# A change to a kernel

A Trainium2 kernel in raw Bass. Each change is traced through the code before it is run; then its result is given, and at the end why.

## The inputs

From the reference program:

~~~python
D_MODEL = 1024
BATCH = 1
SEQ = 256
DEPTH = 1
HEAD_DIM = 64
N_FOX_HEADS = 8
N_DSA_HEADS = 8
N_IDX_HEADS = 4
IDX_DIM = 64
TOPK_MAX = 256
Q_BLOCK = 128
N_BUCKETS = 32
MAX_DISTANCE = 128
D_FF = 4 * D_MODEL
EPS = 1e-6
FOX_W = N_FOX_HEADS * HEAD_DIM
DSA_W = N_DSA_HEADS * HEAD_DIM
SPLIT_SIZES = [
    FOX_W, FOX_W, FOX_W,
    N_FOX_HEADS,
    DSA_W, DSA_W, DSA_W,
    N_IDX_HEADS * IDX_DIM,
    IDX_DIM,
    N_IDX_HEADS,
    D_MODEL, D_MODEL,
]
D_IN = int(sum(SPLIT_SIZES))
SPLIT_POINTS = [int(v) for v in np.cumsum(SPLIT_SIZES)[:-1]]
DEPTH_2 = 2
N_MIXERS = 3
D_FF_2 = 2816
LN_EPS = 1e-5
DEEPNORM_ALPHA = (2 * DEPTH_2) ** 0.25
DEEPNORM_BETA = (8 * DEPTH_2) ** -0.25
A_HEADS = 8
A_HEAD_DIM = D_MODEL // A_HEADS
MOBA_BLOCK = 256
MOBA_TOPK = 3
MOBA_Q_CHUNK = 32
REL_BUCKETS = 32
REL_MAX_EXACT = REL_BUCKETS // 2
REL_MAX_DIST = 128
POOL_WINDOWS = (2, 4, 8, 16)
POOL_GROUP = D_MODEL // len(POOL_WINDOWS)
C_HEADS = 4
C_HEAD_DIM = D_MODEL // C_HEADS
def setup_inputs(seed=0):
    out = dict(first_inputs(seed))
    for name, value in second_inputs(seed + 1).items():
        if name != "x":
            out[name + "_2"] = value
    return out
def setup_inputs(seed=0):
    import zlib
    import numpy as np
    out = dict(_drawn_inputs(seed))
    spreads = {}
    factors = {'g_norm1': 4.212,
     'b_forget': 6.509,
     'g_norm2': 4.159,
     'g_final': 8.031,
     'rel_bias_2': 5.203}
    for name, (base, spread) in spreads.items():
        noise = np.random.default_rng([zlib.crc32(name.encode()), seed]).standard_normal(out[name].shape)
        drawn = base * np.exp(spread * noise) if base else spread * noise
        out[name] = __import__('jax').numpy.asarray(drawn.astype(out[name].dtype))
    for name, factor in factors.items():
        out[name] = (out[name] * factor).astype(out[name].dtype)
    return out
~~~

## The kernel

This version passes the check below. Parts that the changes do not touch are left out, as marked.

~~~python
from contextlib import ExitStack
import numpy as np
import concourse.bass as bass
from concourse import mybir
P = 128
TOK = 2
D = 1024
KT = D // P
HALF = 512
F32 = mybir.dt.float32
F32R = mybir.dt.float32r
ALU = mybir.AluOpType
# ... lines 13 to 16 left out
NF = 8
DH = 64
NI = 4
TOPK = 64
# ... lines 21 to 23 left out
OFF_I = OFF_D + 3 * DSA
N_I = NI * DH + DH + NI
# ... lines 26 to 29 left out
GC = 256
NB = 32
MH = 8
ALPHA = 4 ** 0.25
EPS = 1e-6
LN_EPS = 1e-5
# ... lines 36 to 42 stand in the diff
    units = []
    def add(name, kind, width, kts):
        units.append((name, kind, width, kts))
    add(("misc",), "wide", MISC, KT)
    for n in ("qd", "kd", "vd", "qf", "kf", "vf"):
        add((n,), "wide", HALF, KT)
# ... lines 49 to 54 left out
    for part in range(2):
# ... lines 56 to 75 left out
    for g in range(2):
        add(("bin", g), "deep", D, 4)
    add(("grp",), "deep", HALF, 4)
    for g in range(2):
        add(("bout", g), "deep", D, 4)
    ffn(3)
    return units
# ... lines 83 to 89 stand in the diff
    keys.extend([("qi", 0), ("qi", 1), ("qd", 0), ("F",), ("qd", 1), ("kd", 0), ("kd", 1),
# ... lines 91 to 99 stand in the diff
        chain(("f", f))
    ffn(0)
    keys.append(("tab", 1))
    keys.extend(("moba", c, t) for c in (0, 2, 1, 3) for t in range(TOK))
    chain("my")
    chain("c3")
# ... lines 106 to 112 left out
TURN = psum_turns()
# ... lines 114 to 136 left out
def build(nc, t, out):
    with ExitStack() as ctx:
# ... lines 139 to 142 left out
        def sem(name):
            return ctx.enter_context(nc.semaphore(name))
# ... lines 145 to 152 left out
        X = sb("X", [P, TOK, D])
        Z = sb("Z", [P, TOK, D])
        ROWS = sb("ROWS", [P, 2, D])
        TAB = sb("TAB", [P, 8, TABW])
        ADA = sb("ADA", [P, 4, D])
        PIECE = sb("PIECE", [P, 2, D])
        TMP = sb("TMP", [P, 2, HALF])
        TG = sb("TG", [P, TOK, HALF])
        PR = sb("PR", [P, 2, REV])
        PT = sb("PT", [P, 2, REV])
        SELM = sb("SELM", [P, REV], F32R)
# ... lines 164 to 167 left out
        ONES = sb("ONES", [P, P])
        CM = sb("CM", [P, TABW])
        FT = sb("FT", [NF, 256])
        FTN = sb("FTN", [NF, 256])
        REL = sb("REL", [64, 8])
        CC = sb("CC", [P, KT])
        BF = sb("BF", [P, NF])
# ... lines 175 to 177 left out
        M8 = sb("M8", [P, 8])
        ST = sb("ST", [P, TOK, 12])
        MV = sb("MV", [P, TOK, 2])
        VAR = sb("VAR", [P, TOK])
        RS = sb("RS", [P, TOK])
# ... lines 183 to 186 left out
        ONEHOT = sb("ONEHOT", [NB + 1, REV])
        def over(name, shape, at):
            return nc.alloc_sbuf_tensor_at(name, shape, F32, offset=hid_at + at)
        WADA = over("WADA", [P, 4, 2 * D], 0)
# ... lines 191 to 200 left out
        REVROW = PR[0:8, 1, :]
# ... lines 202 to 206 left out
        Y = [[bank(f"Y{i}{h}") for h in range(2)] for i in range(TOK)]
# ... lines 208 to 219 left out
        tmp_v = sem("tmp_v")
# ... lines 221 to 236 left out
        sel_done = sem("sel_done")
# ... lines 238 to 242 left out
        rs_done = sem("rs_done")
        v_seq = sem("v_seq")
        s_seq = sem("s_seq")
# ... lines 246 to 251 stand in the diff
        piece_used = sem("piece_used")
        in_brow = sem("in_brow")
        in_rows = sem("in_rows")
        rev_out = sem("rev_out")
        in_tab = sem("in_tab")
        uu_done = sem("uu_done")
        in_pool = sem("in_pool")
        out_ready = sem("out_ready")
        out_done = sem("out_done")
        block = ctx.enter_context(nc.Block())
        def taps(u, tile_end):
            _, _, width, kts = UNITS[u]
# ... lines 264 to 267 left out
        for u, (name, kind, _, _) in enumerate(UNITS):
# ... lines 269 to 283 left out
        def emptied(b):
            return tr_free[b % 2], b // 2 + 1
# ... lines 286 to 295 left out
        def _(sp):
            gu, dn = t["ffn_w_gu_2"], t["ffn_w_down_2"]
            def src(name):
                k = name[0]
                i, j = (name[1] // 2, name[1] % 2) if k in ("gu", "dn") else (0, 0)
                return {
# ... lines 302 to 306 left out
                    "wout": lambda: (t["w_out"], 0), "up": lambda: (t["w_mlp1"], name[1] * HALF),
                    "down": lambda: (t["w_mlp2"], 0), "gu": lambda: (gu[i, j], name[2] * GC),
                    "dn": lambda: (dn[i, j], 0), "moba": lambda: (t["a_w_in_2"][0], name[1] * HALF),
# ... lines 310 to 319 stand in the diff
            for u, (name, kind, width, kts) in enumerate(UNITS):
                for half in range(2):
                    if u:
                        sp.wait_ge(wl_done, 4 * u - 2 + 2 * half)
                    n = width * kts // 2
                    dst = RAW[:, half, 0:n]
                    if name[0] == "misc":
                        w = t["w_in"].rearrange("(k p) n -> p k n", p=P)[:, 4 * half:4 * half + 4, :]
                        d = dst.rearrange("p (k n) -> p k n", k=4)
                        parts = [(d[:, :, 0:N_I], w[:, :, OFF_I:OFF_I + N_I]),
                                 (d[:, :, N_I:MISC], w[:, :, OFF_F:OFF_F + NF])]
                    elif name[0] == "grp":
                        w = t["b_w_group_2"][0]
                        parts = [(dst[:, 512 * g:512 * g + 512].rearrange("p (k n) -> p k n", k=2),
                                  w[2 * half + g].rearrange("(k p) n -> p k n", p=P)) for g in range(2)]
                    elif name[0] == "gu":
# ... lines 336 to 338 left out
                        parts = [(d[:, :, g, :], w[:, :, g * DFF2 + c:g * DFF2 + c + GC]) for g in range(2)]
                    elif kind == "wide":
# ... lines 341 to 343 left out
                        parts = [(d[:, 2 * g:2 * g + 2, :],
                                  w[:, 4 * half + 2 * g:4 * half + 2 * g + 2, c:c + HALF]) for g in range(2)]
                    else:
                        m, _ = src(name)
# ... lines 348 to 350 left out
                        d = dst.rearrange("p (k n) -> p k n", n=D)
                        if kts == 4:
                            parts = [(d[:, g, :], w[:, k0 + g, :]) for g in range(2)]
                        else:
                            parts = [(d[:, 0, 512 * g:512 * g + 512], w[:, k0, 512 * g:512 * g + 512])
                                     for g in range(2)]
# ... lines 357 to 365 stand in the diff
            def step(ins):
# ... lines 367 to 380 stand in the diff
            step(gp.memset(IDENT[:, :], 0.0))
            step(gp.affine_select(out=IDENT[:, :], in_=IDENT[:, :], compare_op=ALU.not_equal, fill=1.0, base=0,
                                  pattern=[[-1, P]], channel_multiplier=1))
            step(gp.affine_select(out=TRI[:, :], in_=ONES[:, :], compare_op=ALU.is_ge, fill=0.0, base=0,
                                  pattern=[[1, P]], channel_multiplier=-1))
            step(gp.memset(CM[:, :], 0.0))
# ... lines 387 to 389 left out
            def table(n):
                gp.wait_ge(*emptied(TURN[("tab", n)]))
                gp.dma_start(REVD[n].rearrange("c h x -> h c x"),
                             REVROW[:, :].unsqueeze(1).to_broadcast([8, P, REV])).then_inc(rev_out, 16)
# ... lines 394 to 397 left out
            def rsqrt(n, eps):
                for tok in range(TOK):
                    gp.wait_ge(var_done, 2 * n + tok + 1)
                    step(gp.tensor_scalar(VAR[:, tok:tok + 1], VAR[:, tok:tok + 1], eps, 1.0, ALU.add, ALU.mult))
                    gp.tensor_tensor(RS[:, tok:tok + 1], VAR[:, tok:tok + 1], NHALF[:, :], ALU.pow
                                     ).then_inc(rs_done, 1)
                    gp.wait_ge(rs_done, 2 * n + tok + 1)
            rsqrt(0, EPS)
            table(0)
            gp.wait_ge(tmp_v, TMP_V[("h", 1, 1)])
            step(gp.memset(ADA[:, :, :], 0.0))
# ... lines 409 to 423 stand in the diff
                gp.dma_start(ROWS[:, 0, :], t["ln_g_2"][layer, j].partition_broadcast(P)).then_inc(in_rows, 16)
# ... lines 425 to 431 stand in the diff
            rsqrt(4, LN_EPS / ALPHA ** 2)
            rows("c3", 0, 2)
            rsqrt(5, LN_EPS / ALPHA ** 2)
            rows(("f", 1), 1, 0)
            gp.dma_start(ADA[:, 0, :], t["b_scale_2"][0].partition_broadcast(P)).then_inc(in_pool, 16)
# ... lines 437 to 444 left out
        def _(pe):
            def three(dst, ah, al, wh, wl, first, last):
                pe.matmul(dst, ah, wh, start=first, stop=False)
                pe.matmul(dst, ah, wl, start=False, stop=False)
                return pe.matmul(dst, al, wh, start=False, stop=last)
# ... lines 450 to 461 stand in the diff
                               k == 0, k == kts - 1)
                mm.then_inc(mm_done, 1)
            def deep(u, tok, ah, al, k0, first, last, product):
                kts = UNITS[u][3]
                ts = slice(tok * P, (tok + 1) * P)
                if first and DEEP.get(product):
# ... lines 468 to 476 left out
            def bank_of(key):
                b = TURN[key]
                if b >= 2:
                    pe.wait_ge(*emptied(b - 2))
                return TB[b % 2]
            def turn(key, blocks, source):
# ... lines 483 to 485 left out
                elif key in TMP_V:
                    pe.wait_ge(tmp_v, TMP_V[key])
# ... lines 488 to 495 left out
            def ready(key):
                pe.wait_ge(*emptied(TURN[key]))
            def score(a):
                kind, h = ITEMS[a]
                q, k, _, _, _ = item_views(a)
# ... lines 501 to 507 stand in the diff
                for lo, hi, ql, n in ((0, P, 0, P), (P, REV, P, 256)):
                    dst = SB[a % 2][:, lo:hi]
# ... lines 510 to 525 left out
            def values(a):
                _, _, v, _, dh = item_views(a)
# ... lines 528 to 535 left out
            def slot(a, first, end):
                if first < a <= end:
                    turn_probs(a - 1)
                if a < end:
# ... lines 540 to 546 stand in the diff
                dst = bank_of(("tab", n))
                pe.matmul(dst[0:8, 0:REV], REL[0:NB + 1, :], ONEHOT[:, :], start=True, stop=True
                          ).then_inc(tr_done, 1)
            def ada_sum(c, col):
                dst = bank_of(("ada", c))
# ... lines 552 to 578 stand in the diff
                    late = [((key, 1), n)]
                if u == 1:
# ... lines 581 to 602 left out
            for b in range(2):
                u = UNIT[("br", b)]
                for tok in range(TOK):
                    ready(("y", tok, b))
# ... lines 607 to 635 stand in the diff
            def down_phase(names, blocks, late, product, first, last, need):
                for i, (unit, k0) in enumerate(names):
                    u = UNIT[unit]
                    for tok in range(TOK):
                        ready(need[i] + (tok,))
                        deep(u, tok, HH, HL, k0, first and i == 0, last and i == len(names) - 1, product)
                        if tok == 0:
                            for k in late:
                                from_tmp(k, blocks)
                            late = []
            for part in range(2):
                g4 = range(4 * part, 4 * part + 4)
# ... lines 648 to 653 stand in the diff
                down_phase([(("dn", f, g), 4 * g) for g in range(4)], 2, late, f"f{f}", True, False,
                           [("gu", f, 2 * g + 1) for g in range(4)])
                late = up_phase([(("gu", f, c), ("gu", f, c)) for c in range(8, 11)], 2, None, X, [])
                down_phase([(("dn", f, 4), 0), (("dn", f, 5), 2)], 2, late, f"f{f}", False, True,
                           [("gu", f, 8), ("gu", f, 10)])
            ffn(0, "c2")
            chain_turns(("f", 0), 0, X)
            late = []
# ... lines 662 to 682 stand in the diff
                if i >= 3 and att < 2 * NF + 4:
                    slot(att, 2 * NF, 2 * NF + MH)
# ... lines 685 to 695 left out
            chain_turns("c3", 0, X)
            ffn(1, "c3")
            chain_turns(("f", 1), 0, X)
            ffn(2, ("f", 1))
# ... lines 700 to 711 stand in the diff
            for j in range(4):
                dst = bank_of(("pool", j))
# ... lines 714 to 720 left out
            for tok in range(TOK):
                ts = slice(tok * P, (tok + 1) * P)
                for g in range(4):
                    ready(("pool", g))
                    for k in range(2):
                        o = g * 512 + k * 256
                        quarters(u, tok, o + 256)
                        w = slice(o, o + 256)
                        mm = three(Y[tok][g // 2][:, (g % 2) * 256:(g % 2 + 1) * 256], HH[:, 2 * g + k, ts],
                                   HL[:, 2 * g + k, ts], WH[:, u % 2, w], WL[:, u % 2, w], k == 0, k == 1)
                mm.then_inc(mm_done, 1)
# ... lines 732 to 743 stand in the diff
        @block.scalar
        def _(act):
            seq = [0]
            def step(ins):
# ... lines 748 to 761 stand in the diff
                             ).then_inc(wh_done, 1)
            def high(key, dst, n):
                act.wait_ge(tr_done, TURN[key] + 1)
                act.copy(dst, TB[TURN[key] % 2][:, 0:n].rearrange("p (k n) -> p k n", n=dst.shape[2])
# ... lines 766 to 774 left out
            def taken(key, dst, n):
                act.wait_ge(tr_done, TURN[key] + 1)
                act.copy(dst, TB[TURN[key] % 2][:, 0:n].rearrange("p (k n) -> p k n", n=P)
                         ).then_inc(tr_free[TURN[key] % 2], 1)
            def index_in(tok):
                key = ("qi", tok)
                ts = slice(tok * P, (tok + 1) * P)
                act.wait_ge(tr_done, TURN[key] + 1)
                act.copy(QI[:, :, ts], TB[TURN[key] % 2][:, 0:2 * P].rearrange("p (a n) -> p a n", a=2))
                act.copy(KI[:, ts], TB[TURN[key] % 2][:, 2 * P:3 * P]).then_inc(tr_free[TURN[key] % 2], 1)
            def probs(a):
# ... lines 786 to 789 left out
                for tok, lo, hi in ((0, 0, P), (1, P, REV)):
                    ins = act.activation(PR[:, a % 2, lo:hi], z[:, lo:hi], ACT.Exp,
                                         bias=NM[:, a % 2, tok:tok + 1], accum_out=SM[:, a % 2, tok:tok + 1])
                ins.then_inc(p_done, 1)
            def probs_copy(a):
# ... lines 795 to 797 left out
                act.copy(PT[:, a % 2, :], PTB[:, 0:REV]).then_inc(pt_cp, 1)
            def outputs(a):
                _, _, _, y, dh = item_views(a)
# ... lines 801 to 805 left out
            def slot(a, first, end):
                if first < a <= end:
                    probs_copy(a - 1)
                if a < end:
# ... lines 810 to 817 stand in the diff
                name = UNITS[u][0]
                for tok in range(TOK):
# ... lines 820 to 881 left out
            def up_phase(names, nblk, func, chain, late):
                for i, (unit, key) in enumerate(names):
# ... lines 884 to 887 left out
                    for tok in range(TOK):
                        act.wait_ge(mm_done, 2 * u + tok + 1)
                        n = P * nblk
                        if TG_READ[key + (tok,)]:
                            act.wait_ge(tmp_v, TG_READ[key + (tok,)])
# ... lines 893 to 902 left out
            def down_phase(units, late, n):
                for i, unit in enumerate(units):
                    round_unit(UNIT[unit] + 1)
                    if i == 0:
                        for k, dst in late:
                            high(k, dst, n)
            for part in range(2):
                g4 = range(4 * part, 4 * part + 4)
# ... lines 911 to 961 left out
            for tok in range(TOK):
                act.wait_ge(mm_done, 2 * UNIT[("bin", 1)] + tok + 1)
                act.copy(UU[:, tok, 0:HALF], Y[tok][0][:, :])
                act.copy(UU[:, tok, HALF:D], Y[tok][1][:, :]).then_inc(uu_done, 1)
# ... lines 966 to 975 left out
        def _(ve):
            seq = [0]
            def step(ins):
                seq[0] += 1
                ins.then_inc(v_seq, 1)
                ve.wait_ge(v_seq, seq[0])
            def split_unit(u):
                if u >= len(UNITS):
                    return
                _, _, width, kts = UNITS[u]
                n = width * kts // 4
                for q in range(4):
                    ve.wait_ge(wh_done, 4 * u + q + 1)
                    o = slice(q * n, (q + 1) * n)
                    ve.tensor_tensor(WL[:, u % 2, o], RAW[:, q // 2, (q % 2) * n:(q % 2 + 1) * n],
                                     WH[:, u % 2, o].bitcast(F32), ALU.subtract).then_inc(wl_done, 1)
            def low(key, dst, hi, n):
                ve.wait_ge(th_done, SPLIT_NO[key])
                ve.tensor_tensor(dst, TB[TURN[key] % 2][:, 0:n].rearrange("p (k n) -> p k n", n=dst.shape[2]),
                                 hi.bitcast(F32), ALU.subtract).then_inc(tr_free[TURN[key] % 2], 1)
            def chain_low(name, tok):
                for h in range(2):
                    s = (slice(None), slice(4 * h, 4 * h + 4), slice(tok * P, (tok + 1) * P))
                    low((name, tok, h), AL[s], AH[s], HALF)
            def plain(key, dst, rows, n):
                ve.wait_ge(tr_done, TURN[key] + 1)
                ve.tensor_copy(dst, TB[TURN[key] % 2][0:rows, 0:n]).then_inc(tr_free[TURN[key] % 2], 1)
            def logits(a):
# ... lines 1004 to 1018 left out
                ve.tensor_reduce(NM[:, a % 2, 1:2], z[:, P:REV], AX.X, ALU.max, negate=True).then_inc(m_done, 1)
# ... lines 1020 to 1025 left out
            def stats(buf, tok, rms):
                for h in range(2):
                    ins = ve.bn_stats(ST[:, tok, 6 * h:6 * h + 6], buf[:, tok, h * HALF:(h + 1) * HALF])
                step(ins)
                ins = ve.bn_aggr(MV[:, tok, :], ST[:, tok, :])
                step(ins)
                if rms:
                    ins = ve.scalar_tensor_tensor(VAR[:, tok:tok + 1], MV[:, tok, 0:1], MV[:, tok, 0:1],
                                                  MV[:, tok, 1:2], ALU.mult, ALU.add)
                else:
# ... lines 1036 to 1084 stand in the diff
                    i = piece[0]
                    if i >= 32:
                        return
                    if i == 0:
                        ve.wait_ge(in_brow, 32)
                    ve.wait_ge(in_piece[i % 2], 16 * (i // 2 + 1))
                    dst = ADA[:, i // KT, :]
                    ve.scalar_tensor_tensor(dst, PIECE[:, i % 2, :], CC[:, i % KT:i % KT + 1], dst,
                                            ALU.mult, ALU.add).then_inc(piece_used, 1)
                    ve.wait_ge(piece_used, i + 1)
                    piece[0] += 1
            def forget_in(tok):
                ve.wait_ge(tmp_s, tok + 1)
                ve.tensor_scalar(WI[:, tok, :], UP[tok][:, 320:324], NI ** -0.5, None, ALU.mult)
                ve.tensor_tensor(LF[:, tok, 0, :], UP[tok][:, 324:332], BF[:, :], ALU.add).then_inc(lf_in, 1)
            def forget_out(tok):
# ... lines 1101 to 1107 stand in the diff
                    for tok, lo, hi in ((0, 0, P), (1, P, REV)):
                        r, w = PR[:, 0, lo:hi], WI[:, tok, h:h + 1]
                        if h == 0:
                            ins = ve.tensor_scalar(PR[:, 1, lo:hi], r, w, 0.0, ALU.mult, ALU.add)
                        else:
                            ins = ve.scalar_tensor_tensor(PR[:, 1, lo:hi], r, w, PR[:, 1, lo:hi],
# ... lines 1114 to 1126 stand in the diff
                if u == 0:
                    forget_in(0)
# ... lines 1129 to 1135 left out
                if u == 1:
                    ve.wait_ge(tr_done, TURN[("F",)] + 1)
# ... lines 1138 to 1149 stand in the diff
            for tok in range(TOK):
                chain_low("y", tok)
            ve.wait_ge(sig_done, TOK)
            for b in range(2):
                u = UNIT[("br", b)]
                split_unit(u + 1)
                for tok in range(TOK):
                    ve.wait_ge(mm_done, 2 * u + tok + 1)
                    for h in range(2):
                        g = SIG[:, tok, (1 - b) * D + h * HALF:(1 - b) * D + (h + 1) * HALF]
                        z = Z[:, tok, h * HALF:(h + 1) * HALF] if b == 0 else g
                        ins = ve.tensor_tensor(z, Y[tok][h][:, :], g, ALU.mult)
                    ins.then_inc(y_free[tok], 1)
                    ve.wait_ge(y_free[tok], b + 1)
                    for h in range(2 if b == 1 else 0):
                        s = slice(h * HALF, (h + 1) * HALF)
                        ve.tensor_tensor(Z[:, tok, s], Z[:, tok, s], SIG[:, tok, s], ALU.add).then_inc(tmp_v, 1)
# ... lines 1167 to 1176 stand in the diff
            def gated(u, tok, gate):
                ve.wait_ge(mm_done, 2 * u + tok + 1)
                for h in range(2):
                    s = slice(h * HALF, (h + 1) * HALF)
                    ins = ve.tensor_tensor(Z[:, tok, s], Y[tok][h][:, :], gate[:, s], ALU.mult)
                ins.then_inc(y_free[tok], 1)
                ve.wait_ge(y_free[tok], DEEP["wout" if gate is ADA_G1 else "mlp"] + 1)
                step(ve.tensor_tensor(X[:, tok, :], X[:, tok, :], Z[:, tok, :], ALU.add))
            ADA_G1 = ADA[:, 0, :]
            ADA_G2 = ADA[:, 3, :]
            for tok in range(TOK):
# ... lines 1188 to 1194 stand in the diff
                    if i == 0 and chain:
                        chain_low(chain, 1)
                    split_unit(u + 1)
                    n = P * nblk
                    for tok in range(TOK):
# ... lines 1200 to 1203 left out
                        ve.tensor_tensor(TMP[:, b % 2, 0:n], TG[:, tok, 0:n], other, ALU.mult).then_inc(tmp_v, 1)
# ... lines 1205 to 1208 left out
                        else:
                            k0 = key_kt(key)
# ... lines 1211 to 1231 stand in the diff
                    ve.wait_ge(mm_done, 2 * u + tok + 1)
                    for h in range(2):
                        s = slice(h * HALF, (h + 1) * HALF)
                        ins = ve.scalar_tensor_tensor(Z[:, tok, s], Y[tok][h][:, :], factor, X[:, tok, s],
                                                      ALU.mult, ALU.add)
                    ins.then_inc(y_free[tok], 1)
                    ve.wait_ge(y_free[tok], DEEP[product] + 1)
                    stats(Z, tok, False)
                    ve.wait_ge(in_rows, 48 + 32 * (rows + 1))
# ... lines 1241 to 1280 left out
            for tok in range(TOK):
                ve.wait_ge(mm_done, 2 * UNIT[("grp",)] + tok + 1)
                for h in range(2):
                    s = slice(h * HALF, (h + 1) * HALF)
                    ins = ve.tensor_tensor(Z[:, tok, s], Y[tok][h][:, :], ADA[:, 0, s], ALU.mult)
                    ins.then_inc(tmp_v, 1)
# ... lines 1287 to 1330 left out
~~~

## The check

Each version is built for the chip and then run in the instruction-level simulator with its race detector on. The run must end, and the outputs must be finite and agree with the reference within bounds. A version can fail by a data race, a semaphore race, a deadlock, NaN or inf, wrong values, a read of memory that it has not written, or a refusal by the build. The simulator fills memory that was never written with NaN and refuses most reads of bytes that still belong to an earlier tile.

## Change 1, to the kernel above

~~~diff
--- before.py
+++ after.py
@@ -36,7 +36,9 @@
 MASKED = -1e30
 TAKEN = -3e38
 WINDOWS = (2, 4, 8, 16)
-CONSTANTS = 9
+MODULATION = (2, 0, 1, 0, 3, 3, 3, 3, 3, 3, 3)
+PIECES = sum(MODULATION)
+CONSTANTS = 8
 REV = 384
 TABW = 256
 def weight_units():
@@ -83,7 +85,7 @@
 UNITS = weight_units()
 UNIT = {u[0]: i for i, u in enumerate(UNITS)}
 def psum_turns():
-    keys = [("tab", 0)] + [("ada", c) for c in range(4)]
+    keys = [("tab", 0)]
     def chain(n):
         keys.extend((n, t, h) for t in range(TOK) for h in range(2))
     chain("h")
@@ -91,9 +93,11 @@
                  ("qf", 0), ("qf", 1), ("kf", 0), ("kf", 1)])
     chain("y")
     chain("m")
-    keys.extend(("ada", c) for c in range(4, 12))
+    keys.extend(("ada", c) for c in range(4, 10))
     chain("c1")
-    keys.extend(("up", g, t) for g in range(8) for t in range(TOK))
+    keys.extend(("up", g, t) for g in range(4) for t in range(TOK))
+    keys.extend(("ada", c) for c in (10, 11))
+    keys.extend(("up", g, t) for g in range(4, 8) for t in range(TOK))
     chain("c2")
     def ffn(f):
         keys.extend(("gu", f, c, t) for c in range(11) for t in range(TOK))
@@ -246,6 +250,8 @@
         g_seq = sem("g_seq")
         in_x = sem("in_x")
         in_c = sem("in_c")
+        in_small = sem("in_small")
+        ada_done = sem("ada_done")
         in_wada = [sem(f"in_wada{i}") for i in range(4)]
         wada_used = sem("wada_used")
         in_piece = [sem("in_piece0"), sem("in_piece1")]
@@ -310,10 +316,13 @@
                     "aout": lambda: (t["a_w_out_2"][0], 0), "bin": lambda: (t["b_w_in_2"][0], 0),
                     "bout": lambda: (t["b_w_out_2"][0], 0),
                 }[k]()
-            sp.dma_start(X[:, :, :], t["x"][0].rearrange("(a p) n -> p a n", p=P)).then_inc(in_x, 16)
+            sp.dma_start(CC[:, :], t["c"][0].rearrange("(p k) -> p k", k=KT)).then_inc(in_c, 16)
+            sp.dma_start(PIECE[0:1, :, :], t["b_ada"][0:2 * D].rearrange("(o a n) -> o a n", o=1, a=2)
+                         ).then_inc(in_brow, 16)
             wada = t["w_ada"].rearrange("(p k) n -> p k n", k=KT)
             for k in range(4):
                 sp.dma_start(WADA[:, k, :], wada[:, k, 0:2 * D]).then_inc(in_wada[k], 16)
+            sp.dma_start(X[:, :, :], t["x"][0].rearrange("(a p) n -> p a n", p=P)).then_inc(in_x, 16)
             for k in range(4, KT):
                 sp.wait_ge(wada_used, k - 3)
                 sp.dma_start(WADA[:, k % 4, :], wada[:, k, 0:2 * D]).then_inc(in_wada[k % 4], 16)
@@ -357,9 +366,11 @@
                     for dd, ss in parts:
                         sp.dma_start(dd, ss).then_inc(raw_in[half], 16)
             for tok in range(TOK):
-                sp.wait_ge(out_ready, tok + 1)
-                sp.dma_start(out[0, tok * P:(tok + 1) * P, :], X[:, tok, :]).then_inc(out_done, 16)
-            sp.wait_ge(out_done, 16 * TOK)
+                for h in range(2):
+                    s = slice(h * HALF, (h + 1) * HALF)
+                    sp.wait_ge(out_ready, 2 * tok + h + 1)
+                    sp.dma_start(out[0, tok * P:(tok + 1) * P, s], X[:, tok, s]).then_inc(out_done, 16)
+            sp.wait_ge(out_done, 32 * TOK)
         @block.gpsimd
         def _(gp):
             seq = [0]
@@ -367,14 +378,10 @@
                 seq[0] += 1
                 ins.then_inc(g_seq, 1)
                 gp.wait_ge(g_seq, seq[0])
-            gp.dma_start(CC[:, :], t["c"][0].rearrange("(p k) -> p k", k=KT)).then_inc(in_c, 16)
-            gp.dma_start(BF[:, :], t["b_forget"].partition_broadcast(P)).then_inc(in_c, 16)
-            gp.dma_start(REL[0:NB, :], t["rel_bias"]).then_inc(in_c, 16)
-            gp.dma_start(ONEHOT[:, :], t["onehot"]).then_inc(in_c, 16)
+            gp.dma_start(BF[:, :], t["b_forget"].partition_broadcast(P)).then_inc(in_small, 16)
+            gp.dma_start(REL[0:NB, :], t["rel_bias"]).then_inc(in_small, 16)
+            gp.dma_start(ONEHOT[:, :], t["onehot"]).then_inc(in_small, 16)
             gp.dma_start(ROWS[:, 0, :], t["g_norm1"].partition_broadcast(P)).then_inc(in_rows, 16)
-            step(gp.memset(ADA[:, 0:2, :], 0.0))
-            gp.dma_start(ADA[0:1, 0:2, :], t["b_ada"][0:2 * D].rearrange("(o a n) -> o a n", o=1, a=2)
-                         ).then_inc(in_brow, 16)
             step(gp.memset(REL[NB:NB + 1, :], MASKED))
             step(gp.memset(NHALF[:, :], -0.5))
             step(gp.memset(ONES[:, :], 1.0))
@@ -409,15 +416,18 @@
             gp.dma_start(ADA[0:1, :, :], t["b_ada"][2 * D:6 * D].rearrange("(o a n) -> o a n", o=1, a=4)
                          ).then_inc(in_brow, 16)
             wada = t["w_ada"].rearrange("(p k) n -> p k n", k=KT)
-            for i in range(32):
-                if i >= 2:
-                    gp.wait_ge(piece_used, i - 1)
-                gp.dma_start(PIECE[:, i % 2, :], wada[:, i % KT, 2 * D + (i // KT) * D:3 * D + (i // KT) * D]
-                             ).then_inc(in_piece[i % 2], 16)
+            def pieces(first, end):
+                for i in range(first, end):
+                    if i >= 2:
+                        gp.wait_ge(piece_used, i - 1)
+                    gp.dma_start(PIECE[:, i % 2, :], wada[:, i % KT, 2 * D + (i // KT) * D:3 * D + (i // KT) * D]
+                                 ).then_inc(in_piece[i % 2], 16)
+            pieces(0, PIECES + 2)
             gp.wait_ge(tr_done, TURN[("y", 1, 1)] + 1)
             gp.dma_start(ROWS[:, 0, :], t["g_norm2"].partition_broadcast(P)).then_inc(in_rows, 16)
             gp.dma_start(ROWS[:, 1, :], t["g_final"].partition_broadcast(P)).then_inc(in_rows, 16)
             rsqrt(1, EPS)
+            pieces(PIECES + 2, 32)
             rsqrt(2, EPS)
             def rows(before, layer, j):
                 gp.wait_ge(tmp_v, TMP_V[(before, 1, 1)])
@@ -425,7 +435,7 @@
                 gp.dma_start(ROWS[:, 1, :], t["ln_b_2"][layer, j].partition_broadcast(P)).then_inc(in_rows, 16)
             rows("c2", 0, 0)
             gp.wait_ge(y_done, 2 * NF)
-            gp.dma_start(REL[0:NB, :], t["rel_bias_2"]).then_inc(in_c, 16)
+            gp.dma_start(REL[0:NB, :], t["rel_bias_2"]).then_inc(in_small, 16)
             rsqrt(3, LN_EPS / ALPHA ** 2)
             table(1)
             rows(("f", 0), 0, 1)
@@ -450,12 +460,14 @@
             def quarters(u, tok, end):
                 if tok == 0:
                     pe.wait_ge(wl_done, taps(u, end))
-            def wide(u, tok):
+            def wide(u, tok, chain=None):
                 _, _, width, kts = UNITS[u]
                 if u in wide_before:
                     pe.wait_ge(*up_read[wide_before[u], tok])
                 ts = slice(tok * P, (tok + 1) * P)
                 for k in range(kts):
+                    if chain and k % 4 == 0:
+                        ready((chain, tok, k // 4))
                     quarters(u, tok, (k + 1) * width)
                     w = slice(k * width, (k + 1) * width)
                     mm = three(UP[tok][:, 0:width], AH[:, k, ts], AL[:, k, ts], WH[:, u % 2, w], WL[:, u % 2, w],
@@ -501,7 +513,7 @@
                 if h == 0 or (kind, h) == ("m", 4):
                     ready({"d": ("kd", 1), "f": ("kf", 1), "m": ("moba", 2 + h // 4, 1)}[kind])
                 if a == 0:
-                    pe.wait_ge(sel_done, 1)
+                    pe.wait_ge(sel_done, 2)
                 if a >= 2:
                     pe.wait_ge(p_done, a - 1)
                 last = kind == "m"
@@ -540,7 +552,7 @@
                     score(a)
                 if first < a <= end:
                     values(a - 1)
-            pe.wait_ge(in_c, 64)
+            pe.wait_ge(in_small, 48)
             pe.wait_ge(g_seq, CONSTANTS)
             pe.wait_ge(cmr_done, 1)
             def rev_row(n):
@@ -552,27 +564,30 @@
                 pe.matmul(dst[:, :], ONES[:, :], ADA[:, col // 2, (col % 2) * HALF:(col % 2 + 1) * HALF],
                           start=True, stop=True).then_inc(tr_done, 1)
             rev_row(0)
+            parts = [(1, 0), (0, 0), (1, 1), (0, 1)]
+            pe.wait_ge(in_brow, 16)
+            for row, h in parts:
+                pe.matmul(Y[row][h][:, :], ONES[0:1, :], PIECE[0:1, row, h * HALF:(h + 1) * HALF],
+                          start=True, stop=False)
             pe.wait_ge(wada_used, KT)
-            for c in range(4):
-                ada_sum(c, c)
+            for row, h in parts:
+                pe.matmul(Y[row][h][:, :], ONES[:, :], ADA[:, row, h * HALF:(h + 1) * HALF],
+                          start=False, stop=True).then_inc(ada_done, 1)
             chain_turns("h", 0, Z)
             att = 0
             late = []
             for u in range(11):
                 name = UNITS[u][0]
-                if u == 0:
-                    ready(("h", 0, 1))
-                wide(u, 0)
+                wide(u, 0, "h" if u == 0 else None)
                 if u == 0:
                     chain_turns("h", 1, Z)
-                    ready(("h", 1, 1))
                 for key, n in late:
                     from_tmp(key, n)
                 late = []
                 if u >= 4:
                     slot(att, 0, 2 * NF)
                     att += 1
-                wide(u, 1)
+                wide(u, 1, "h" if u == 0 else None)
                 if name[0] in ("misc", "qd", "kd", "qf", "kf"):
                     key, n = ("qi", 3) if name[0] == "misc" else (name[0], 4)
                     from_tmp((key, 0), n)
@@ -607,29 +622,28 @@
                     deep(u, tok, AH, AL, 4 * b, True, True, f"br{b}")
             chain_turns("m", 0, Z)
             u = UNIT[("wout", 0)]
-            ready(("m", 0, 1))
+            ready(("m", 0, 0))
             deep(u, 0, AH, AL, 0, True, False, "wout")
             chain_turns("m", 1, Z)
-            ready(("m", 1, 1))
+            ready(("m", 1, 0))
             deep(u, 1, AH, AL, 0, True, False, "wout")
-            pe.wait_ge(piece_used, 32)
-            for c in range(4, 12):
+            pe.wait_ge(piece_used, PIECES)
+            for c in range(4, 10):
                 ada_sum(c, c - 4)
             for tok in range(TOK):
+                ready(("m", tok, 1))
                 deep(u + 1, tok, AH, AL, 4, False, True, "wout")
             chain_turns("c1", 0, Z)
             def up_phase(names, blocks, chain, buf, late):
                 for i, (unit, key) in enumerate(names):
                     u = UNIT[unit]
-                    if i == 0 and chain:
-                        ready((chain, 0, 1))
-                    wide(u, 0)
-                    if i == 0 and chain:
+                    wide(u, 0, chain)
+                    if chain:
                         chain_turns(chain, 1, buf)
-                        ready((chain, 1, 1))
                     for k in late:
                         from_tmp(k, blocks)
-                    wide(u, 1)
+                    wide(u, 1, chain)
+                    chain = None
                     from_tmp(key + (0,), blocks)
                     late = [key + (1,)]
                 return late
@@ -648,6 +662,10 @@
                 late = up_phase([(("up", g), ("up", g)) for g in g4], 4, "c1" if part == 0 else None, Z, [])
                 down_phase([(("down", g), 4 * (g % 4)) for g in g4], 4, late, "mlp", part == 0, part == 1,
                            [("up", g) for g in g4])
+                if part == 0:
+                    pe.wait_ge(piece_used, 32)
+                    for c in (10, 11):
+                        ada_sum(c, c - 4)
             chain_turns("c2", 0, X)
             def ffn(f, chain):
                 late = up_phase([(("gu", f, c), ("gu", f, c)) for c in range(8)], 2, chain, X, [])
@@ -662,21 +680,19 @@
             att = 2 * NF
             for i, c in enumerate((0, 2, 4, 1, 3, 5)):
                 u = UNIT[("moba", c)]
-                if i == 0:
-                    ready((("f", 0), 0, 1))
-                wide(u, 0)
+                chain = ("f", 0) if i == 0 else None
+                wide(u, 0, chain)
                 if i == 0:
                     chain_turns(("f", 0), 1, X)
-                    pe.wait_ge(in_c, 80)
+                    pe.wait_ge(in_small, 64)
                     rev_row(1)
-                    ready((("f", 0), 1, 1))
                 for k in late:
                     from_tmp(k, 4)
                 late = []
                 if i >= 3:
                     slot(att, 2 * NF, 2 * NF + MH)
                     att += 1
-                wide(u, 1)
+                wide(u, 1, chain)
                 if c < 4:
                     from_tmp(("moba", c, 0), 4)
                     late = [("moba", c, 1)]
@@ -700,12 +716,11 @@
             chain_turns(("f", 2), 0, X)
             for g in range(2):
                 u = UNIT[("bin", g)]
-                if g == 0:
-                    ready((("f", 2), 0, 1))
+                ready((("f", 2), 0, g))
                 deep(u, 0, AH, AL, 4 * g, g == 0, g == 1, "bin")
                 if g == 0:
                     chain_turns(("f", 2), 1, X)
-                    ready((("f", 2), 1, 1))
+                ready((("f", 2), 1, g))
                 deep(u, 1, AH, AL, 4 * g, g == 0, g == 1, "bin")
             pe.wait_ge(uu_done, 2)
             pe.wait_ge(in_pool, 32)
@@ -732,12 +747,11 @@
             chain_turns("g", 0, Z)
             for g in range(2):
                 u = UNIT[("bout", g)]
-                if g == 0:
-                    ready(("g", 0, 1))
+                ready(("g", 0, g))
                 deep(u, 0, AH, AL, 4 * g, g == 0, g == 1, "bout")
                 if g == 0:
                     chain_turns("g", 1, Z)
-                    ready(("g", 1, 1))
+                ready(("g", 1, g))
                 deep(u, 1, AH, AL, 4 * g, g == 0, g == 1, "bout")
             chain_turns("c4", 0, X)
             ffn(3, "c4")
@@ -748,14 +762,14 @@
                 seq[0] += 1
                 ins.then_inc(s_seq, 1)
                 act.wait_ge(s_seq, seq[0])
-            def round_unit(u):
+            def round_unit(u, quarters=range(4)):
                 if u >= len(UNITS):
                     return
                 _, _, width, kts = UNITS[u]
                 n = width * kts // 4
                 if u >= 2:
                     act.wait_ge(mm_done, 2 * (u - 2) + 2)
-                for q in range(4):
+                for q in quarters:
                     if q % 2 == 0:
                         act.wait_ge(raw_in[q // 2], 32 * (u + 1))
                     act.copy(WH[:, u % 2, q * n:(q + 1) * n], RAW[:, q // 2, (q % 2) * n:(q % 2 + 1) * n]
@@ -810,8 +824,9 @@
                     probs(a)
                 if first < a <= end:
                     outputs(a - 1)
-            round_unit(0)
+            round_unit(0, (0, 1))
             chain_high("h", 0)
+            round_unit(0, (2, 3))
             att = 0
             places = {"qd": QD, "kd": KD, "qf": QF, "kf": KF}
             for u in range(11):
@@ -1036,49 +1051,61 @@
                     ins = ve.tensor_copy(VAR[:, tok:tok + 1], MV[:, tok, 1:2])
                 ins.then_inc(var_done, 1)
             def normalise(name, tok, src, dst, rms, gain, offset, turned=True):
+                for h in range(2):
+                    s = slice(h * HALF, (h + 1) * HALF)
+                    if rms:
+                        ins = ve.tensor_tensor(Z[:, tok, s], src[:, tok, s], gain[:, s], ALU.mult)
+                    else:
+                        ins = ve.scalar_tensor_tensor(Z[:, tok, s], src[:, tok, s], MV[:, tok, 0:1], gain[:, s],
+                                                      ALU.subtract, ALU.mult)
+                step(ins)
                 ve.wait_ge(rs_done, 2 * CHAIN[name] + tok + 1)
                 for h in range(2):
                     s = slice(h * HALF, (h + 1) * HALF)
-                    if rms:
-                        step(ve.tensor_scalar(dst[:, tok, s], src[:, tok, s], RS[:, tok:tok + 1], None, ALU.mult))
+                    if offset is None:
+                        ins = ve.tensor_scalar(dst[:, tok, s], Z[:, tok, s], RS[:, tok:tok + 1], None, ALU.mult)
                     else:
-                        step(ve.tensor_scalar(dst[:, tok, s], src[:, tok, s], MV[:, tok, 0:1],
-                                              RS[:, tok:tok + 1], ALU.subtract, ALU.mult))
-                    ins = ve.tensor_tensor(dst[:, tok, s], dst[:, tok, s], gain[:, s], ALU.mult)
-                    if offset is not None:
-                        step(ins)
-                        ins = ve.tensor_tensor(dst[:, tok, s], dst[:, tok, s], offset[:, s], ALU.add)
-                    if turned:
-                        ins.then_inc(tmp_v, 1)
-                if not turned:
-                    ins.then_inc(out_ready, 1)
+                        ins = ve.scalar_tensor_tensor(dst[:, tok, s], Z[:, tok, s], RS[:, tok:tok + 1],
+                                                      offset[:, s], ALU.mult, ALU.add)
+                    ins.then_inc(tmp_v if turned else out_ready, 1)
             ve.wait_ge(g_seq, CONSTANTS)
             ve.tensor_copy(CMR[:, :], CM[:, :])
             ve.tensor_copy(IDR[:, :], IDENT[:, :]).then_inc(cmr_done, 1)
-            ve.wait_ge(in_x, 16)
-            for tok in range(TOK):
-                stats(X, tok, True)
-            ve.wait_ge(in_c, 64)
-            ve.wait_ge(g_seq, CONSTANTS)
-            ve.wait_ge(in_brow, 16)
+            ve.wait_ge(in_c, 16)
             acc = ADA[:, 0:2, :].rearrange("p a n -> p (a n)")
             for k in range(KT):
                 ve.wait_ge(in_wada[k % 4], 16 * (k // 4 + 1))
-                ins = ve.scalar_tensor_tensor(acc, WADA[:, k % 4, :], CC[:, k:k + 1], acc, ALU.mult, ALU.add)
+                if k == 0:
+                    ins = ve.tensor_scalar(acc, WADA[:, 0, :], CC[:, 0:1], None, ALU.mult)
+                else:
+                    ins = ve.scalar_tensor_tensor(acc, WADA[:, k % 4, :], CC[:, k:k + 1], acc, ALU.mult, ALU.add)
                 ins.then_inc(wada_used, 1)
                 ve.wait_ge(wada_used, k + 1)
+                if k == 3:
+                    ve.wait_ge(in_x, 16)
+                    for tok in range(TOK):
+                        stats(X, tok, True)
+                if k == 5:
+                    for tok in range(TOK):
+                        ve.wait_ge(rs_done, tok + 1)
+                        ins = ve.tensor_scalar(Z[:, tok, :], X[:, tok, :], RS[:, tok:tok + 1], None, ALU.mult)
+                    step(ins)
+            ve.wait_ge(in_rows, 16)
+            def modulated(tok, h):
+                s = slice(h * HALF, (h + 1) * HALF)
+                if tok == 0:
+                    ve.wait_ge(ada_done, 2 * h + 2)
+                    step(ve.scalar_tensor_tensor(ADA[:, 1, s], Y[1][h][:, :], 1.0, ROWS[:, 0, s], ALU.add, ALU.mult))
+                step(ve.tensor_tensor(Z[:, tok, s], Z[:, tok, s], ADA[:, 1, s], ALU.mult))
+                ve.tensor_tensor(Z[:, tok, s], Z[:, tok, s], Y[0][h][:, :], ALU.add).then_inc(tmp_v, 1)
+            modulated(0, 0)
+            modulated(0, 1)
+            chain_low("h", 0)
+            split_unit(0)
+            modulated(1, 0)
+            modulated(1, 1)
+            chain_low("h", 1)
             plain(("tab", 0), REVROW[:, :], 8, REV)
-            split_unit(0)
-            for c in range(4):
-                plain(("ada", c), ADA[:, c // 2, (c % 2) * HALF:(c % 2 + 1) * HALF], P, HALF)
-            ve.wait_ge(in_rows, 16)
-            for c in (2, 3):
-                ve.wait_ge(*emptied(TURN[("ada", c)]))
-            step(ve.scalar_tensor_tensor(ADA[:, 1, :], ADA[:, 1, :], 1.0, ROWS[:, 0, :], ALU.add, ALU.mult))
-            normalise("h", 0, X, Z, True, ADA[:, 1, :], ADA[:, 0, :])
-            chain_low("h", 0)
-            normalise("h", 1, X, Z, True, ADA[:, 1, :], ADA[:, 0, :])
-            chain_low("h", 1)
             piece = [0]
             def modulation(n):
                 for _ in range(n):
@@ -1101,7 +1128,7 @@
                 ve.wait_ge(lf_mid, tok + 1)
                 ve.scalar_tensor_tensor(LFS[:, tok, :], LF[:, tok, 0, :], 0.0, LF[:, tok, 2, :],
                                         ALU.min, ALU.subtract).then_inc(lf_done, 1)
-            def top_keys():
+            def index_scores():
                 ve.wait_ge(rev_out, 16)
                 for h in range(NI):
                     ve.wait_ge(r_done, h + 1)
@@ -1114,13 +1141,14 @@
                                                           ALU.mult, ALU.add)
                     ins.then_inc(r_used, 1)
                     ve.wait_ge(r_used, h + 1)
-                step(ve.tensor_tensor(PR[:, 1, 0:P], PR[:, 1, 0:P], CM[:, P:TABW], ALU.add))
+                ve.tensor_tensor(PR[:, 1, 0:P], PR[:, 1, 0:P], CM[:, P:TABW], ALU.add)
                 step(ve.tensor_tensor(PR[:, 1, P:REV], PR[:, 1, P:REV], CM[:, :], ALU.add))
-                for lo, hi in ((0, P), (P, REV)):
-                    for _ in range(TOPK // 8):
-                        step(ve.max(M8[:, :], PR[:, 1, lo:hi]))
-                        step(ve.match_replace(PR[:, 1, lo:hi], M8[:, :], PR[:, 1, lo:hi], TAKEN))
-                ve.tensor_scalar(SELM[:, :], PR[:, 1, :], TAKEN / 3, MASKED, ALU.is_gt, ALU.mult).then_inc(sel_done, 1)
+            def top_keys(lo, hi):
+                for _ in range(TOPK // 8):
+                    step(ve.max(M8[:, :], PR[:, 1, lo:hi]))
+                    step(ve.match_replace(PR[:, 1, lo:hi], M8[:, :], PR[:, 1, lo:hi], TAKEN))
+                ve.tensor_scalar(SELM[:, lo:hi], PR[:, 1, lo:hi], TAKEN / 3, MASKED, ALU.is_gt, ALU.mult
+                                 ).then_inc(sel_done, 1)
             att = 0
             for u in range(11):
                 split_unit(u + 1)
@@ -1138,12 +1166,16 @@
                     ve.tensor_scalar(FT[:, :], TB[TURN[("F",)] % 2][0:NF, 0:256], 1.0, None, ALU.mult)
                     ve.tensor_scalar(FTN[:, :], TB[TURN[("F",)] % 2][0:NF, 0:256], -1.0, None, ALU.mult
                                      ).then_inc(tr_free[TURN[("F",)] % 2], 1)
-                    top_keys()
+                    index_scores()
+                if u == 2:
+                    top_keys(0, P)
+                if u == 3:
+                    top_keys(P, REV)
                     ve.wait_ge(in_tab, 16)
                 if u >= 4:
                     slot(att, 0, 2 * NF)
                     att += 1
-                modulation(2 if u < 4 else 4)
+                modulation(MODULATION[u])
             while att <= 2 * NF:
                 slot(att, 0, 2 * NF)
                 att += 1
@@ -1167,10 +1199,10 @@
                     if b == 1:
                         chain_low("m", tok)
             split_unit(UNIT[("wout", 0)] + 1)
-            for c in range(4, 12):
+            for c in range(4, 10):
                 plain(("ada", c), ADA[:, (c - 4) // 2, (c % 2) * HALF:(c % 2 + 1) * HALF], P, HALF)
             ve.wait_ge(in_rows, 48)
-            for c in (10, 11):
+            for c in (8, 9):
                 ve.wait_ge(*emptied(TURN[("ada", c)]))
             step(ve.scalar_tensor_tensor(ADA[:, 2, :], ADA[:, 2, :], 1.0, ROWS[:, 0, :], ALU.add, ALU.mult))
             split_unit(UNIT[("wout", 1)] + 1)
@@ -1188,7 +1220,8 @@
                 gated(UNIT[("wout", 1)], tok, ADA_G1)
                 stats(X, tok, True)
                 normalise("c1", tok, X, Z, True, ADA[:, 2, :], ADA[:, 1, :])
-                chain_low("c1", tok) if tok == 0 else None
+                if tok == 0:
+                    chain_low("c1", 0)
             def up_phase(names, nblk, square, chain, late):
                 for i, (unit, key) in enumerate(names):
                     u = UNIT[unit]
@@ -1211,21 +1244,26 @@
                             low(key + (0,), HL[:, k0:k0 + nblk, 0:P], HH[:, k0:k0 + nblk, 0:P], n)
                             late = [(key + (1,), (slice(None), slice(k0, k0 + nblk), slice(P, 256)))]
                 return late
-            def down_phase(units, late, n):
+            def down_phase(units, late, n, pieces=0):
                 for i, unit in enumerate(units):
                     split_unit(UNIT[unit] + 1)
                     if i == 0:
                         for k, s in late:
                             low(k, HL[s], HH[s], n)
+                    modulation(pieces)
             for part in range(2):
                 g4 = range(4 * part, 4 * part + 4)
                 late = up_phase([(("up", g), ("up", g)) for g in g4], 4, True, "c1" if part == 0 else None, [])
-                down_phase([("down", g) for g in g4], late, HALF)
+                down_phase([("down", g) for g in g4], late, HALF, 2 if part == 0 else 0)
+                if part == 0:
+                    for c in (10, 11):
+                        plain(("ada", c), ADA_G2[:, (c % 2) * HALF:(c % 2 + 1) * HALF], P, HALF)
             for tok in range(TOK):
                 gated(UNIT[("down", 7)], tok, ADA_G2)
                 stats(X, tok, True)
                 normalise("c2", tok, X, X, True, ROWS[:, 1, :], None)
-                chain_low("c2", tok) if tok == 0 else None
+                if tok == 0:
+                    chain_low("c2", 0)
             def layer_norm(name, unit, product, factor, rows, turned=True):
                 u = UNIT[unit]
                 for tok in range(TOK):
~~~

### Trace

1. The hunks, in order.
 - Constants: `MODULATION`, `PIECES`, and `CONSTANTS` from 9 to 8.
 - `psum_turns`: `("ada", 0..3)` removed; `("ada", 10/11)` moved between the `up` groups. This renumbers `TURN` and the counts waited for on `tr_free`.
 - New semaphores `in_small`, `ada_done`.
 - SP: loads CC and a bias row into `PIECE[0:1]`; X moves later; output goes out in halves.
 - GpSimd: small loads count on `in_small`; the first ADA memset is gone; `pieces` is split.
 - PE: `wide` takes a chain and waits per half; bias and sums go straight into Y; `ada` 4..9 and 10..11 are separated; several `ready` calls move.
 - ScalarE: `round_unit(0)` in two halves.
 - VectorE: `normalise` rewritten, first chain becomes `modulated`, `plain(("tab", 0), ...)` follows both `chain_low("h", ...)`; `top_keys` split; modulation rescheduled.

2. Constants. The printed `step` calls lose exactly one, `step(gp.memset(ADA[:, 0:2, :], 0.0))`, so the count falls from 9 to 8. No accumulator needs that memset now: at k = 0 `ve.tensor_scalar(acc, WADA[:, 0, :], CC[:, 0:1], None, ALU.mult)` writes all of `acc`. Closed.

3. Turns. With the new list, `("tab",0)` is turn 0, `("h",0,0)` 1, `("h",0,1)` 2, `("h",1,0)` 3, `("h",1,1)` 4. The tail of `psum_turns` is left out; numbering by list position is what `emptied` and `tr_done >= TURN[key] + 1` need. Banks are 0, 1, 0, 1, 0. `emptied(b)` is `tr_free[b % 2], b // 2 + 1`. So turn 2 may be written once `tr_free[0] >= 1`, which is the emptying of `tab` 0. In the old list turns 1..4 lay between `tab` and `h`, and VectorE emptied `tab` before any `h` turn. Who empties it now, and when, is taken up in step 8.

4. Semaphores for the loads. `in_c` now receives one CC load, and VectorE waits 16. Three small loads give `in_small` 48, waited by PE before `rev_row(0)`; the later REL load gives 64, waited before `rev_row(1)`. BF is read in `forget_in` with no VectorE wait on `in_small`, yet its `tmp_s` wait follows ScalarE work on unit 0. The printed PE wait of 48 precedes unit 0, though the line that raises `tmp_s` is left out. `in_brow` 16 comes from SP; the second increment is issued by GpSimd only after `tmp_v` for `("h",1,1)`, which follows the PE's wait of 16. No mix-up.

5. PE into Y. `ONES[0:1, :]` and `PIECE[0:1, row, ...]` both start at partition 0 with K = 1, and the 512 fp32 columns fill one bank. Each of four banks receives one `start=True` and then one `start=False` matmul. By the Trainium skill's PSUM page, `first_mm` clears the bits of that bank and quadrant and the next matmul accumulates where bits are set; the banks differ, so no group clears another's. The ADA operands are complete by `pe.wait_ge(wada_used, KT)`. Legal.

6. VectorE start. `stats` runs at k = 3 after `in_x`; GpSimd `rsqrt(0, EPS)` needs only `var_done`; the scaling at k = 5 waits `rs_done` 1 and 2. SP queues the X load before its first `wada_used` wait, so this does not circle. PE raises `ada_done` in the order (1,0), (0,0), (1,1), (0,1); `modulated(0, h)` waits `2 * h + 2`, which covers both banks it reads. It rewrites `ADA[:, 1, s]` after the matmul that read that half. Each VectorE instruction reads a single PSUM tensor. These close.

7. PE and ScalarE first chain. After `rev_row(0)` PE sends the sums, then `chain_turns("h", 0, Z)`. Turn 1 uses bank 1: `bank_of` has `b >= 2` false, so only `tmp_v` is waited. `modulated(0,0)` and `modulated(0,1)` raise `tmp_v`. ScalarE runs `round_unit(0, (0, 1))`, whose inputs come from SP, and then `chain_high("h", 0)`. `high` waits `tr_done >= 2` for turn 1, and proceeds.

8. Turn 2 is `("h",0,1)`. Can PE write it? `bank_of` says `if b >= 2: pe.wait_ge(*emptied(b - 2))`, here `tr_free[0] >= 1`. The only turn of bank 0 before it is turn 0, emptied by `plain(("tab", 0), REVROW[:, :], 8, REV)`. In the new VectorE stream that line stands after:
 `modulated(0, 0)`, `modulated(0, 1)`, `chain_low("h", 0)`, `split_unit(0)`, `modulated(1, 0)`, `modulated(1, 1)`, `chain_low("h", 1)`.
 Inside `chain_low("h", 0)`, h = 0 calls `low(("h",0,0), ...)`, which raises `tr_free[1]` to 1, not `tr_free[0]`. Then h = 1 calls `low(("h",0,1), ...)` and waits `th_done` at `SPLIT_NO[("h",0,1)]`. That comes from ScalarE's `high` of the same key, which waits `tr_done >= 3`. PE's third turn is turn 2, which waits `tr_free[0] >= 1`.
 The circle is: VectorE waits for ScalarE, ScalarE for PE, PE for a VectorE instruction further down VectorE's own stream. VectorE is strict FIFO on the Trainium skill's PSUM page, and the wait stands ahead of `plain`.

9. Could something else raise `tr_free[0]`? It is raised by `low`, `plain`, `taken`, `index_in` and the F copies, each for its own turn. Every other bank-0 turn is 2 or later and must follow PE's turn 2. `turn` has lines left out, so its call to `bank_of` is not printed; without that wait it would overwrite the unread table in TB[0], a failure anyway. `table(0)` on GpSimd merely waits on the same `emptied(0)`.

10. Remaining places. `MODULATION` sums to 2 + 1 + 7·3 = 24, and PE waits `piece_used` 24 before `ada` 4..9, which use rows 0..2. `pieces(0, 26)` waits at most `piece_used` 24 at i = 25. The last eight modulations are 2 in each of four down units, giving 32 before `ada` 10 and 11. `PIECE` is reloaded only after `tmp_v`, after the bias matmuls. `sel_done` is raised twice and waited as 2. `out_ready` rises once per half, 4 in all, and `out_done` reaches 64 = 32·TOK. No second fault appears in these.

11. Weighing. The fault of step 8 lies on every schedule, before unit 0 is multiplied: nothing depends on timing, and semaphores only rise here. Everything else traced closes or lies later. The forecast is that PE stops before the transpose of `("h",0,1)`, VectorE in `chain_low("h", 0)`, ScalarE in `chain_high("h", 0)`, and the run ends as a deadlock.

Verdict before the run: it deadlocks (chance of passing: 4 in 100).

### Result

The version deadlocked.

~~~text
DeadlockException: Deadlock detected!
simulate(): machine quiescent with 26 timeline(s) still parked — deadlock:
  core 0 I-10577: parked on SemWait { wait: SyncWait { sync_type: semaphore, id: 111, ant_name: Some("th_done"), wait_mode: sem_ge_imm, wait_value: Some(2), wait_reg: None }, receive_overhead_ns: 7 }
  core 0 I-795: parked on SemWait { wait: SyncWait { sync_type: semaphore, id: 112, ant_name: Some("tr_free0"), wait_mode: sem_ge_imm, wait_value: Some(1), wait_reg: None }, receive_overhead_ns: 8 }
  core 0 I-84: parked on SemWait { wait: SyncWait { sync_type: semaphore, id: 103, ant_name: Some("wl_done"), wait_mode: sem_ge_imm, wait_value: Some(2), wait_reg: None }, receive_overhead_ns: 0 }
[cut]
~~~

## Trying a fix

Step 8 found it: `th_done` 2 is VectorE's wait in `chain_low("h", 0)`, `tr_free0` 1 is PE's for turn 2, and `wl_done` 2 is SP's behind them. The list is cut. `plain(("tab", 0), ...)` must precede `chain_low("h", 0)`, with both first `modulated` calls still ahead.

~~~diff
--- before.py
+++ after.py
@@ -1101,4 +1101,5 @@
             modulated(0, 0)
             modulated(0, 1)
+            plain(("tab", 0), REVROW[:, :], 8, REV)
             chain_low("h", 0)
             split_unit(0)
@@ -1106,5 +1107,4 @@
             modulated(1, 1)
             chain_low("h", 1)
-            plain(("tab", 0), REVROW[:, :], 8, REV)
             piece = [0]
             def modulation(n):
~~~

The copy waits only for `tr_done` 1, which PE raises in `rev_row(0)` before any `h` turn, so `tr_free[0]` reaches 1 and PE can write turn 2. The empties of bank 0 then follow turn order, and no count or space total changes. The main risk is a second fault that the early stop hid, in the split modulation, the Y banks or the new `normalise`; the printed lines show none. Chance of passing: 80 in 100.

The patched version stopped with an error in the simulator.

~~~text
RuntimeError: Attempt to update semaphore #149 in_brow in software dma but it must start at 0 and instead its value is 16
~~~

### A second try, on top of the first

The first fault is gone and one that it hid now shows: GpSimd reaches its `b_ada` load only after `tmp_v` for `("h", 1, 1)`. The message says a software DMA found `in_brow` at 16 where it must start at 0. The change's SP load into `PIECE[0:1, :, :]` raised it to 16, and GpSimd's load into `ADA[0:1, :, :]` then adds 16; before the change both came from GpSimd. Step 4 checked only the order and counts. The repair here gives SP's bias row its own semaphore, waited as 16 by PE, and VectorE's wait on `in_brow` falls from 32 to 16. Adding the row to `in_c` would also serve, but would tie two unlike waits together. In the printed lines `in_c` is now SP's alone and `in_small`, `in_rows`, `in_piece` and `in_pool` are GpSimd's.

~~~diff
--- before.py
+++ after.py
@@ -252,4 +252,5 @@
         in_c = sem("in_c")
         in_small = sem("in_small")
+        in_bias = sem("in_bias")
         ada_done = sem("ada_done")
         in_wada = [sem(f"in_wada{i}") for i in range(4)]
@@ -319,5 +320,5 @@
             sp.dma_start(CC[:, :], t["c"][0].rearrange("(p k) -> p k", k=KT)).then_inc(in_c, 16)
             sp.dma_start(PIECE[0:1, :, :], t["b_ada"][0:2 * D].rearrange("(o a n) -> o a n", o=1, a=2)
-                         ).then_inc(in_brow, 16)
+                         ).then_inc(in_bias, 16)
             wada = t["w_ada"].rearrange("(p k) n -> p k n", k=KT)
             for k in range(4):
@@ -566,5 +567,5 @@
             rev_row(0)
             parts = [(1, 0), (0, 0), (1, 1), (0, 1)]
-            pe.wait_ge(in_brow, 16)
+            pe.wait_ge(in_bias, 16)
             for row, h in parts:
                 pe.matmul(Y[row][h][:, :], ONES[0:1, :], PIECE[0:1, row, h * HALF:(h + 1) * HALF],
@@ -1114,5 +1115,5 @@
                         return
                     if i == 0:
-                        ve.wait_ge(in_brow, 32)
+                        ve.wait_ge(in_brow, 16)
                     ve.wait_ge(in_piece[i % 2], 16 * (i // 2 + 1))
                     dst = ADA[:, i // KT, :]
~~~

`in_brow` is now 0 when GpSimd's load first raises it, and `in_bias` counts only SP's load, so the refusal cannot recur. Each wait still stands for the same data: PE for the bias row, VectorE for the second load. One more semaphore is used, of the 256 on the core, of which some are reserved. The remaining risk is a later hidden fault, since the simulator has so far passed little beyond the first chain. Chance of passing: 82 in 100.

The patched version passed the check.

The pass confirms that the table copy ahead of `chain_low("h", 0)` and the split of `in_brow` cure both faults; the patched version was not run on a chip. The copy gives up its later place in VectorE's stream. The first cause says "`tr_free0` 1 is PE's", but `table(0)` on GpSimd awaits the same value, and "`th_done` 2" as VectorE's rests on the left-out `SPLIT_NO`. VectorE's old wait at 32 also counted the bias row. The first try's "the printed lines show none" is false: both loads that raise `in_brow`, one from SP and one from GpSimd, are printed.

## Why change 1 failed

A turn may be written once the turn two before it is emptied, and that emptying may not stand behind a wait that needs the new turn. Before the change four `ada` turns lay between the table and the `h` chain, and `plain(("tab", 0), ...)` came ahead of both `chain_low("h", ...)` calls.

The second fault has its own rule: the simulator lets a software DMA take up a semaphore only at 0. The Trainium skill's DMA page likewise wants a semaphore dedicated to DMA and at 0 at its first DMA use. SP's load uses hardware descriptor generation and GpSimd's uses software, so GpSimd's load, whose semaphore already stands at SP's 16, is refused even though each wait is ordered. No run shows what a chip would do with this shared semaphore. Before the change GpSimd issued both loads.

A chip would hang on the first fault too: the circle comes from the code's waits, and the Trainium skill gives VectorE a strict FIFO queue.

The trace in hindsight. Step 8 decided it, and it holds: the run went past the first chain once `plain` was moved. Recounted: `MODULATION` gives 24, `pieces(0, 26)` waits at most 24, and `out_done` reaches 64. On the doubt of step 9, the `tr_free0` line alone does not show that PE parked, but the cure by the moved `plain` bears the circle out.

Step 4's "No mix-up" is false for `in_brow`: its order and counts were right, but it did not ask which kind of DMA raised the semaphore. Step 11's "Everything else traced closes or lies later" falls with it for that semaphore. Step 4's closing of the `BF` read rests on a left-out line that raises `tmp_s`. The first run did not reach step 10's later checks; the patched version passed with those lines unchanged.

To carry over. When turns are removed from a shared bank rotation, recompute which earlier turn each new turn must wait to be emptied, and check that the emptying instruction stands in its engine's stream before any wait that depends on the new turn. When a load moves to another engine, check also that the first software DMA on its semaphore still finds it at 0; a semaphore that a hardware DMA has raised before and that still stands above 0 fails that.
